# A change to a kernel

A Trainium2 kernel in raw Bass. Each change is traced through the code before it is run; then its result is given, and at the end why.

## The inputs

From the reference program:

~~~python
D_MODEL = 1024
BATCH = 1
SEQ = 256
DEPTH = 2
HEAD_DIM = 64
ROPE_THETA = 10000.0
EPS = 1e-6
Q_BLOCK = 128
A_HEADS = 4
MOBA_BLOCK = 256
MOBA_TOPK = 3
B_HEADS = 8
B_KV_HEADS = 2
WINDOW = 128
C_HEADS = 4
C_HALF = HEAD_DIM // 2
N_BRANCH = 3
D_FF = 2816
CONV_W = 3
A_W = A_HEADS * HEAD_DIM
B_QW = B_HEADS * HEAD_DIM
B_KVW = B_KV_HEADS * HEAD_DIM
C_W = C_HEADS * HEAD_DIM
IN_SIZES = (A_W, A_W, A_W, B_QW, B_KVW, B_KVW, C_W, C_W, C_W, N_BRANCH * D_MODEL)
IN_COLS = sum(IN_SIZES)
SPLIT_POINTS = tuple(np.cumsum(IN_SIZES)[:-1].tolist())
DEPTH_2 = 4
N_MIXERS = 3
RET_HEADS = 4
RET_DK = D_MODEL // RET_HEADS
RET_DV = 2 * RET_DK
RET_CHUNK = 128
GN_EPS = 1e-5
LRU_WIDTH = (5 * D_MODEL) // 4
LRU_BLOCKS = 10
LRU_BLOCK_DIM = LRU_WIDTH // LRU_BLOCKS
CONV_WIDTH = 4
LRU_C = 8.0
MLA_HEADS = 8
MLA_NOPE = 128
MLA_ROPE = 64
MLA_V = 128
MLA_Q_RANK = 384
MLA_KV_RANK = 256
ATTN_BLOCK = 128
D_FF_2 = 4 * D_MODEL
ROPE_BASE = 10000.0
LN_EPS = 1e-5
RMS_EPS = 1e-6
def setup_inputs(seed=0):
    out = dict(first_inputs(seed))
    for name, value in second_inputs(seed + 1).items():
        if name != "x":
            out[name + "_2"] = value
    return out
def setup_inputs(seed=0):
    import zlib
    import numpy as np
    out = dict(_drawn_inputs(seed))
    spreads = {}
    factors = {'qn_a': 8.0,
     'kn_a': 8.0,
     'qn_b': 8.0,
     'kn_b': 8.0,
     'sinks': 7.847,
     'qn_c': 4.759,
     'kn_c': 4.295,
     'subln': 4.365,
     'mlp_norm': 3.463,
     'conv_b': 5.791,
     'ret_gn_g_2': 8.0,
     'lru_conv_b_2': 8.0,
     'lru_b_a_2': 8.0,
     'lru_b_x_2': 8.0,
     'mla_q_norm_2': 8.0,
     'mla_kv_norm_2': 8.0,
     'mla_w_uq_2': 3.663}
    for name, (base, spread) in spreads.items():
        noise = np.random.default_rng([zlib.crc32(name.encode()), seed]).standard_normal(out[name].shape)
        drawn = base * np.exp(spread * noise) if base else spread * noise
        out[name] = __import__('jax').numpy.asarray(drawn.astype(out[name].dtype))
    for name, factor in factors.items():
        out[name] = (out[name] * factor).astype(out[name].dtype)
    return out
~~~

## The kernel

This version passes the check below. Parts that the changes do not touch are left out, as marked.

~~~python
from contextlib import ExitStack, contextmanager
import numpy as np
import concourse.bass as bass
from concourse import mybir
ALU = mybir.AluOpType
ACT = mybir.ActivationFunctionType
F32 = mybir.dt.float32
F32R = mybir.dt.float32r
I32 = mybir.dt.int32
AX = mybir.AxisListType.X
P = 128
S = 256
TT = S // P
# ... lines 14 to 20 stand in the diff
ALPHA = (2.0 * 4) ** 0.25
A_H, B_H, B_KV, C_H = 4, 8, 2, 4
# ... lines 23 to 37 left out
C_ID = 0
# ... lines 39 to 44 left out
C_INV = C_SS32 + TT * 32
C_LAM = C_INV + 2
C_ALL = C_LAM + DEPTH
PF_ATTN, PF_MLP, PF_CB, PF_CW = 0, 8, 16, 60
PF = 192
G_RET, G_LCW, G_LCB, G_BA, G_BX, G_LAM, G_QN, G_KN = 0, 32, 72, 82, 92, 102, 112, 115
G_ALL = 117
NORMS = 8
LN_G, LN_B = 0, NORMS * DT
T_QA, T_KA, T_QB, T_KB, T_QC, T_KC, T_SUB = 0, 64, 128, 192, 256, 288, 320
T_SINK, T_L = 384, 392
T_ALL = 520
def shape_constants():
# ... lines 58 to 65 left out
    for dim, cc, ss in ((HD, C_CC64, C_SS64), (32, C_CC32, C_SS32)):
        inv = (1.0 / (np.float32(10000.0) ** (np.arange(0, dim, 2, dtype=np.float32) / np.float32(dim)))).astype(np.float32)
        ang = np.arange(S, dtype=np.float32)[:, None] * inv[None, :]
# ... lines 69 to 76 left out
    c[:, C_INV + 1] = np.tile(inv, 4)
# ... lines 78 to 93 left out
    def at(self, turns, more=0):
# ... lines 95 to 128 left out
def plan():
    slots, banks, tabs, his = Ring(NSLOT), Ring(NBANK), Ring(1), Ring(1)
# ... lines 131 to 136 left out
    def bank(name, ns, hi=False):
        for n in ns:
            banks.take(name, n)
            if hi:
                his.take(name, n)
# ... lines 142 to 148 stand in the diff
            slot("w_in", [c])
# ... lines 150 to 204 left out
    def layer_norm(n):
        tabs.take("ln", n, weight=32)
        if n < 7:
            bank("ln", [(n, k) for k in range(4)], True)
# ... lines 209 to 222 left out
    def retention(n):
# ... lines 224 to 229 left out
        for h in range(4):
            bank(k + "o", [2 * h, 2 * h + 1])
            for c in (16 + 2 * h, 17 + 2 * h):
                slot(k + "w", [c])
# ... lines 234 to 239 stand in the diff
    mlp(0)
# ... lines 241 to 288 left out
def build(nc, I, out):
    slots, banks, tabs, his = plan()
    with ExitStack() as ctx:
        def sb(name, *shape, dt=F32):
            return ctx.enter_context(nc.sbuf_tensor(name, [P, *shape], dt))
# ... lines 294 to 299 left out
        x = sb("x", TT, D)
        xn = sb("xn", TT, D)
        spl = [sb(f"split{i}", 2 * DT * S, dt=F32R) for i in range(2)]
        con = sb("con", C_ALL)
        par = sb("par", DEPTH, PF)
# ... lines 305 to 315 stand in the diff
        acc = ctx.enter_context(nc.psum_tensor("acc", [P, TT, D], F32))
        def area(at, *shape):
            n = int(np.prod(shape))
            a = arena[:, at:at + n]
            if len(shape) == 2:
                return a.rearrange("p (a b) -> p a b", b=shape[1])
            if len(shape) == 3:
                return a.rearrange("p (a b c) -> p a b c", b=shape[1], c=shape[2])
            return a
        ident = con[:, C_ID:C_ID + P]
        causal = con[:, C_CAUSAL:C_CAUSAL + MAP]
# ... lines 327 to 337 stand in the diff
        v1 = area(3328, TT, QKV - ROPED)
# ... lines 339 to 391 left out
        slot_lo = [sem(f"slot_lo{r}") for r in range(NSLOT)]
# ... lines 393 to 399 stand in the diff
                 "ry_ready lru_nl lru_exp lru_ratio lru_root lru_gated lru_product lru_y kpe_copied mcT_ready ckv_squared ckv_var ckv_std cn_ready rope_w "
                 "mla_max mla_probs tab_full tab_free hi_out product_ready ln_var ln_std ln_scaled ln_gained turned_gained trig_ready stored").split()
        V = {n: sem(n) for n in names}
        block = ctx.enter_context(nc.Block())
        def full(eng, u, turns):
            eng.wait_ge(bank_full[u.r], u.uses.at(turns, 1))
# ... lines 406 to 415 left out
            def ahead(self, u, turns, last=None):
                self.upto(u.seq + AHEAD, turns, last)
# ... lines 418 to 424 left out
        def evacuated(eng, u, turns):
            eng.wait_ge(bank_read[u.r], u.uses.at(turns, 2))
        @block.sync
        def _(sp):
            def load(u, turns, *moves):
                sp.wait_ge(slot_lo[u.r], u.uses.at(turns, 1))
                for dst, src in moves:
                    sp.dma_start(dst, src).then_inc(slot_full[u.r], 16)
# ... lines 433 to 444 left out
            sp.dma_start(con[:, :], I["consts"]).then_inc(V["loaded"], 16)
            with sp.Fori(0, DEPTH) as L:
                t = {"L": L}
                def of(name):
# ... lines 449 to 454 stand in the diff
                put(slots["w_p", 3], t, rows(of("w_pc"), 0))
# ... lines 456 to 463 left out
                with sp.Fori(0, 4) as it:
                    for s in (1, 2):
                        step(s, {"L": L, "it": it}, it * 512)
                for s in (9, 10):
# ... lines 468 to 473 stand in the diff
                for k, w in enumerate(("ln_g_2", "ln_b_2")):
                    sp.dma_start(tab[:, k * D:(k + 1) * D],
                                 I[w][n // 2, n % 2, :].rearrange("(o d) -> o d", o=1).to_broadcast([P, D]))\
                        .then_inc(V["tab_full"], 16)
            def mlp(n):
                w1, w2 = I["mlp_w1_2"][n], I["mlp_w2_2"][n]
# ... lines 480 to 490 left out
            def retention(n):
# ... lines 492 to 495 left out
                sp.wait_ge(V["tab_free"], u.uses.at(t, 1))
                sp.dma_start(tab[:, 0:RH * MAP], I["decay"]).then_inc(V["tab_full"], 16)
# ... lines 498 to 538 left out
        def _(pe):
# ... lines 540 to 557 left out
            def wait(sem, value):
                flush()
                pe.wait_ge(sem, value)
# ... lines 561 to 566 left out
            def open_bank(u, turns):
                pe.wait_ge(bank_read[u.r], u.uses.at(turns, 1))
                return bank[u.r], bank_full[u.r]
# ... lines 570 to 638 left out
            def norm_transposes(us, turns, sem, count):
                opened = [None] * len(us)
                for tt in range(TT):
                    wait(sem, count + tt + 1)
# ... lines 643 to 658 left out
            pe.wait_ge(V["loaded"], 16)
            pe.wait_ge(V["rows_loaded"], ROWS_DMAS * 16)
            pe.wait_ge(V["zeroed"], 1)
            o, end = open_bank(banks["par", 0], {})
            for i in range(DEPTH):
# ... lines 664 to 673 stand in the diff
                    ab = pairs(m)
# ... lines 675 to 688 left out
            with pe.Fori(0, DEPTH) as L:
# ... lines 690 to 709 left out
                def probs(g, js, first):
# ... lines 711 to 714 left out
                    for j in range(len(js)):
                        src = sc1[:, g % 2, j if g < 3 else 2 * j, :]
# ... lines 717 to 759 left out
                for b, (ks, cs) in enumerate((((0, 1), (0,)), ((2, 3, 4, 5), (1, 2)), ((6, 7), (3,)))):
                    if b == 2:
                        wait(V["yc_ready"], L + 1)
# ... lines 763 to 778 left out
                def up(s, turns):
                    for gv in range(2):
                        two_tiles(slots["up", (s, gv)], banks["up", (s, gv)], turns,
# ... lines 782 to 787 stand in the diff
            in_sbuf("x0", t)
            def layer_norm(n):
                norm_transposes(normed(n), t, V["ln_scaled"], 2 * n)
# ... lines 791 to 796 left out
            def retention(n):
# ... lines 798 to 802 left out
                wait(V["rot_out"], (8, 19)[n])
# ... lines 804 to 926 left out
        def col(a, n=1):
            return stat[:, a:a + n]
# ... lines 929 to 938 left out
        LAM, LAM_E, NLAM, SUBG = 312, 314, 316, 320
# ... lines 940 to 942 left out
        PROD, JUNK = 512, 576
# ... lines 944 to 981 left out
        def _(act):
            A = nc.scalar.activation
            def copy(o, i, u, func=ACT.Copy, **kw):
                return A(o, i, func, **kw).then_inc(bank_read[u.r], 1)
            def split(u, turns):
                act.wait_ge(slot_full[u.r], u.fills.at(turns, u.weight))
                act.wait_ge(slot_free[u.r], u.uses.at(turns, 1))
                A(whi[u.r][:, 0:u.cols], raw[u.r][:, 0:u.cols], ACT.Copy).then_inc(slot_hi[u.r], 1)
            weights = Splitter(split)
            act.dma_start(posi[:, :], I["positions_2"].to_broadcast([P, S])).then_inc(V["pos_loaded"], 16)
            act.dma_start(x[:, :, :], I["x"][0].rearrange("(t p) d -> p t d", p=P)).then_inc(V["x_loaded"], 16)
            for i in range(DEPTH):
                taps = I["conv_w"][i].rearrange("j (f p) -> (j f) p", p=P)
                for dst, src in ((prows[0:8, i, 0, :], I["attn_norm"][i].rearrange("(f p) -> f p", p=P)),
                                 (prows[8:16, i, 0, :], I["mlp_norm"][i].rearrange("(f p) -> f p", p=P)),
                                 (prows[16:60, i, 0, :], I["conv_b"][i].rearrange("(f p) -> f p", p=P)),
# ... lines 998 to 1027 stand in the diff
                    act.wait_ge(V["x_ready"], count + tt + 1)
                    A(xn[:, tt, :], x[:, tt, :], ACT.Square, accum_out=col(N_SSQ + tt)).then_inc(V["x_squared"], 1)
                    act.wait_ge(V["var_ready"], count + tt + 1)
                    A(col(N_STD + tt), col(N_VAR + tt), ACT.Sqrt).then_inc(V["std_ready"], 1)
# ... lines 1032 to 1040 left out
            def exps(maxed, probs, g, turns, count, scale, sc, sink=False):
# ... lines 1042 to 1044 left out
                for tt in range(TT):
                    c0, c1 = tt * P, (2 * tt + 1) * P
                    for j in range(4):
                        s = sc[:, g % 2, j, c0:c1]
                        i = A(s, s, ACT.Exp, bias=sm(g, 1, tt, j), scale=scale, accum_out=sm(g, 2, tt, j))
                i.then_inc(V[probs], 1)
            def hi_part(name, k, o, turns):
                u = banks[name, k]
                full(act, u, turns)
# ... lines 1054 to 1064 stand in the diff
                    A(o, qk[:, :, c:c + n], ACT.Square).then_inc(V["qk_squared"], 1)
                for c in range(9):
# ... lines 1067 to 1073 left out
                        squares(tmab[0][:, :, 0:512], QA1, 512, (0, 1))
                    if c == 6:
# ... lines 1076 to 1081 stand in the diff
                    weights.ahead(slots["w_in", 9 + n], t)
                    u = banks["g", n]
                    full(act, u, t)
# ... lines 1085 to 1159 left out
            def layer_norm(n, last=False):
                roots_next()
                for tt in range(TT):
                    act.wait_ge(V["ln_var"], 2 * n + tt + 1)
                    A(col(LSTD + tt), col(LVAR + tt), ACT.Sqrt).then_inc(V["ln_std"], 1)
                if not last:
                    for k in range(4):
                        act.wait_ge(V["turned_gained"], 4 * n + k + 1)
                        A(hT[0][:, 2 * k:2 * k + 2, :], gained[:, k, :, :], ACT.Copy).then_inc(V["hi_out"], 1)
            def mlp(n):
                w1, w2 = f"w1_{n}", f"w2_{n}"
# ... lines 1171 to 1191 left out
            def retention(n):
# ... lines 1193 to 1195 left out
                for c in range(8, 16):
                    weights.ahead(slots[k + "w", c], t)
                    if n == 0 and c == 8:
                        act.wait_ge(V["softplus_in"], 1)
                        A(col(SPE, LT), col(SPA, LT), ACT.Exp, scale=-1.0).then_inc(V["softplus_exp"], 1)
                    copies(k + "w", c, rv[:, :, (c - 8) * 256:(c - 7) * 256])
                for h in range(RH):
                    weights.ahead(slots[k + "w", 16 + 2 * h], t)
                    act.wait_ge(V["gn_var"], 4 * n + h + 1)
                    A(col(LSTD, 2), col(LVAR, 2), ACT.Sqrt).then_inc(V["gn_std"], 1)
# ... lines 1206 to 1209 left out
                for i in range(8):
# ... lines 1211 to 1216 stand in the diff
            layer_norm(0)
# ... lines 1218 to 1236 left out
            for g in range(2):
# ... lines 1238 to 1241 left out
                act.drain()
                A(lr[:, fs, :], la[:, fs, :], ACT.Square).then_inc(V["lru_exp"], 1)
# ... lines 1244 to 1304 left out
        def _(dve):
            T, TS, TTO = nc.vector.tensor_copy, nc.vector.tensor_scalar, nc.vector.tensor_tensor
            STT, RED = nc.vector.scalar_tensor_tensor, nc.vector.tensor_reduce
            def d():
                dve.drain()
# ... lines 1310 to 1314 left out
            def lo_part(name, k, o, turns):
                u = banks[name, k]
                dve.wait_ge(V["hi_out"], his[name, k].uses.at(turns, 1))
                k = k if isinstance(k, int) else k[1]
# ... lines 1319 to 1348 stand in the diff
            full(dve, u, {})
            for i in range(DEPTH):
                o = bank[u.r][:, i * PF:(i + 1) * PF]
                T(par[:, i, 0:60], o[:, 0:60])
# ... lines 1353 to 1365 stand in the diff
                nc.vector.reciprocal(col(r, n), col(std, n))
# ... lines 1367 to 1370 left out
            def rms_norm(name, turns, count, gain, first, added=None):
                for tt in range(TT):
# ... lines 1373 to 1375 left out
                    TS(col(N_VAR + tt), col(N_SSQ + tt), 1.0 / D, EPS, ALU.mult, ALU.add).then_inc(V["var_ready"], 1)
# ... lines 1377 to 1381 left out
                    TS(xn[:, tt, :], x[:, tt, :], col(N_R + tt), None, ALU.mult).then_inc(V["xn_ready"], 1)
                weights.upto(first, turns)
                for k in range(4):
# ... lines 1385 to 1391 left out
                    i.then_inc(bank_read[u.r], 1)
            def masked_max(name, ms, turns, sc, g, mask, scale, maxed, sink=None):
                for j, m in enumerate(ms):
                    u = banks[name, m]
                    full(dve, u, turns)
                    TTO(sc[:, g % 2, j, :], bank[u.r][:, 0:MAP], mask, ALU.add).then_inc(bank_read[u.r], 1)
# ... lines 1398 to 1401 left out
                if sink is None:
                    TS(sm(g, 1), sm(g, 0), -scale, None, ALU.mult).then_inc(V[maxed], 1)
                else:
# ... lines 1405 to 1409 left out
                    TS(sm(g, 1), sm(g, 0), -1.0, None, ALU.mult)
# ... lines 1411 to 1413 left out
            def lo_hidden(h, turns, r):
# ... lines 1415 to 1439 stand in the diff
                        u = banks["qkv", c]
                        full(dve, u, t)
                        for c0, n, o, at in chunk_parts(c):
# ... lines 1443 to 1448 stand in the diff
                ks = col(K_SSQ, 68).rearrange("p (t h) -> p t h", t=TT)
# ... lines 1450 to 1456 left out
                TS(kv[:, :, 18:34], ks[:, :, 18:34], 1.0 / 32, EPS, ALU.mult, ALU.add).then_inc(V["qk_var"], 1)
# ... lines 1458 to 1473 left out
                for i in (1, 3, 5):
                    u = banks["qk", i]
                    full(dve, u, t)
                    T(qkT[:, 2 * i:2 * i + 2, :], bank[u.r][:, :].rearrange("p (a s) -> p a s", s=S))\
                        .then_inc(bank_read[u.r], 1)
# ... lines 1479 to 1482 left out
                def values(g, js):
# ... lines 1484 to 1489 left out
                    if g >= 3:
# ... lines 1491 to 1496 left out
                        for tt in range(TT):
                            c0, c1 = tt * P, (2 * tt + 1) * P
# ... lines 1499 to 1551 left out
                def lo_merged(f):
                    dve.wait_ge(V["hi_out"], his["merged", f].uses.at(t, 1))
                    TTO(mrgs[1][:, 2 * f:2 * f + 2, :], mrg[:, f, :].rearrange("p (a s) -> p a s", s=S),
                        f32(mrgs[0][:, 2 * f:2 * f + 2, :]), ALU.subtract).then_inc(V["merged"], 1)
                for b in range(3):
# ... lines 1557 to 1560 left out
                    for f in range(4):
# ... lines 1562 to 1565 left out
                        TTO((mt1 if b else mrg)[:, f, :], bank[u.r][:, :],
                            gat[:, 8 * b + 2 * f:8 * b + 2 * f + 2, :].rearrange("p a s -> p (a s)"),
                            ALU.mult).then_inc(bank_read[u.r], 1)
                        if b == 2:
                            d()
                            TTO(mrg[:, f, :], mrg[:, f, :], mt1[:, f, :], ALU.add).then_inc(V["merge_added"], 1)
                            if f:
                                lo_merged(f - 1)
                lo_merged(3)
                weights.ahead(slots["w_p", 3], t)
                for c in range(4):
                    weights.ahead(slots["w_out", c], t)
                rms_norm("n2", t, L * 4 + 2, PF_MLP, slots["up", (0, 0)].seq, L * 4)
                last = slots["down", 11].seq
                def step(s, turns, n):
                    for gv in range(2):
# ... lines 1582 to 1593 left out
                        i.then_inc(bank_read[u.r], 1)
# ... lines 1595 to 1607 left out
            def copies(name, k, dst):
                u = banks[name, k]
                full(dve, u, t)
                T(dst, bank[u.r][:, :].rearrange("p (a s) -> p a s", s=dst.shape[-1])).then_inc(bank_read[u.r], 1)
            def turn_x(name, keys):
                for k in keys:
                    lo_part(name, k, hT, t)
            def layer_norm(n, last=False):
                def variance(tt):
                    dve.wait_ge(V["acc_full"], 8 + 2 * n + tt + 1)
                    STT(out=xn[:, tt, :], in0=x[:, tt, :], scalar=ALPHA, in1=acc[:, tt, :], op0=ALU.mult, op1=ALU.add)
                    d()
                    for h in range(2):
                        nc.vector.bn_stats(col(BN + 12 * tt + 6 * h, 6), xn[:, tt, h * 512:(h + 1) * 512])
                    d()
                    nc.vector.bn_aggr(col(MV + 2 * tt, 2), col(BN + 12 * tt, 12))
                    d()
                    TS(col(LVAR + tt), col(MV + 2 * tt + 1), LN_EPS, None, ALU.add).then_inc(V["ln_var"], 1)
                def scaled(tt):
                    dve.wait_ge(V["ln_std"], 2 * n + tt + 1)
                    nc.vector.reciprocal(col(LR + tt), col(LSTD + tt))
                    d()
                    TS(xn[:, tt, :], xn[:, tt, :], col(MV + 2 * tt), col(LR + tt), ALU.subtract, ALU.mult)\
                        .then_inc(V["ln_scaled"], 1)
                variance(0)
                variance(1)
                scaled(0)
                scaled(1)
                if not last:
                    def lo(k):
                        dve.wait_ge(V["hi_out"], his["ln", (n, k)].uses.at(t, 1))
                        TTO(hT[1][:, 2 * k:2 * k + 2, :], gained[:, k, :, :], f32(hT[0][:, 2 * k:2 * k + 2, :]),
                            ALU.subtract).then_inc(bank_read[banks["ln", (n, k)].r], 1)
                    for k in range(4):
                        u = banks["ln", (n, k)]
                        full(dve, u, t)
                        for j in range(2):
                            f = n * DT + 2 * k + j
                            i = TS(gained[:, k, j, :], bank[u.r][:, j * S:(j + 1) * S],
                                   parl[:, LN_G + f:LN_G + f + 1], parl[:, LN_B + f:LN_B + f + 1], ALU.mult, ALU.add)
                        i.then_inc(V["turned_gained"], 1)
                        if k:
                            lo(k - 1)
                    lo(3)
                else:
                    d()
                dve.wait_ge(V["tab_full"], tabs["ln", n].fills.at(t, 32))
                TTO(x[:, 0, :], xn[:, 0, :], tab[:, 0:D], ALU.mult)
                d()
                TTO(x[:, 0, :], x[:, 0, :], tab[:, D:2 * D], ALU.add)
                dve.wait_ge(V["ln_gained"], n + 1)
                dve.drain().then_inc(V["x_ready"], 1)
                dve.drain().then_inc(V["tab_free"], 1)
            def mlp(n):
                w1, w2 = f"w1_{n}", f"w2_{n}"
                def step(s, turns):
# ... lines 1664 to 1667 left out
                    if s:
                        weights.ahead(slots[w2, s], turns)
                    lo_hidden(his[f"hid{n}", s], turns, s % 3)
                step(0, t)
                with dve.Fori(0, 4) as it, weights.loop(slots[w1, 1].seq, 6):
                    for s in (1, 2, 3):
                        step(s, {"it": it})
                for s in (13, 14, 15):
                    step(s, t)
                weights.ahead(slots[w2, 16], t)
            def project(name, n):
                for c in range(n):
                    weights.ahead(slots[name, c], t)
            def softplus():
                TS(col(SPZ, LT), parg[:, G_LAM:G_LAM + LT], -1.0, None, ALU.mult)
                d()
                TTO(col(SPA, LT), parg[:, G_LAM:G_LAM + LT], col(SPZ, LT), ALU.max).then_inc(V["softplus_in"], 1)
                dve.wait_ge(V["softplus_exp"], 1)
                TS(col(SPZ2, LT), col(SPE, LT), 2.0, None, ALU.add)
# ... lines 1687 to 1717 left out
            def retention(n):
# ... lines 1719 to 1733 left out
                for h in range(RH):
# ... lines 1735 to 1748 left out
                    for tt, u in enumerate(us):
                        TS(ro[:, tt, h * RDV:(h + 1) * RDV], bank[u.r][:, :], col(MV + 2 * tt), col(LR + tt),
                           ALU.subtract, ALU.mult).then_inc(bank_read[u.r], 1)
                    weights.ahead(slots[k + "w", 17 + 2 * h], t)
                weights.ahead(slots[k + "wo", 0], t)
                def lo(i):
                    dve.wait_ge(V["hi_out"], his[k + "t", i].uses.at(t, 1))
                    TTO(ryT[1][:, 2 * i:2 * i + 2, :], rg[:, 2 * i:2 * i + 2, :], f32(ryT[0][:, 2 * i:2 * i + 2, :]),
                        ALU.subtract).then_inc(V["ry_ready"], 1)
                for c in range(16, 24):
                    evacuated(dve, banks[k + "w", c], t)
                for i in range(8):
                    u = banks[k + "t", i]
                    full(dve, u, t)
                    for j in range(2):
                        f = 2 * i + j
                        last = STT(out=rg[:, f, :], in0=bank[u.r][:, j * S:(j + 1) * S],
                                   scalar=parg[:, G_RET + 16 * n + f:G_RET + 16 * n + f + 1], in1=rg[:, f, :],
                                   op0=ALU.mult, op1=ALU.mult)
                    last.then_inc(bank_read[u.r], 1)
                    if i:
# ... lines 1770 to 1775 stand in the diff
            layer_norm(0)
            mlp(0)
            layer_norm(1)
            for c in range(5):
                weights.ahead(slots["lw", c], t)
                u = banks["lw", c]
                dve.wait_ge(V["conv_scaled"], 44 + c + 1)
                for sh in (1, 2, 3):
                    for j in range(2):
                        f = 2 * c + j
                        tap = G_LCW + 10 * (3 - sh) + f
# ... lines 1787 to 1790 left out
                last.then_inc(bank_read[u.r], 1)
# ... lines 1792 to 1821 left out
            for g in range(2):
                fs = slice(5 * g, 5 * g + 5)
                dve.wait_ge(V["hi_out"], his["lru", g].uses.at(t, 1))
                TTO(lyT[1][:, fs, :], lr[:, fs, :], f32(lyT[0][:, fs, :]), ALU.subtract).then_inc(V["lru_y"], 1)
            project("lwo", 5)
            layer_norm(2)
            mlp(1)
            layer_norm(3)
            for c in range(2):
                weights.ahead(slots["mw", c], t)
            dve.wait_ge(V["ckv_squared"], 1)
            TS(col(C_VAR, 2), col(C_SSQ, 2), 1.0 / QR, EPS, ALU.mult, ALU.add)
            TS(col(C_VAR + 2, 2), col(C_SSQ + 2, 2), 1.0 / KVR, EPS, ALU.mult, ALU.add).then_inc(V["ckv_var"], 1)
# ... lines 1835 to 1843 left out
            for i in range(3):
# ... lines 1845 to 1850 left out
                last.then_inc(bank_read[u.r], 1)
            for f in range(3):
                n = 2 if f < 2 else 1
                dve.wait_ge(V["hi_out"], his["mc", f].uses.at(t, 1))
                TTO(mcT[1][:, 2 * f:2 * f + n, :], mcg[:, 2 * f:2 * f + n, :], f32(mcT[0][:, 2 * f:2 * f + n, :]),
                    ALU.subtract).then_inc(V["mcT_ready"], 1)
            for i in range(4):
                weights.ahead(slots["muq", i], t)
            def values_out(i):
# ... lines 1860 to 1862 left out
                T(mv[:, tt, g * 512:(g + 1) * 512], bank[u.r][:, :]).then_inc(bank_read[u.r], 1)
# ... lines 1864 to 1873 left out
            for g in range(2):
# ... lines 1875 to 1877 left out
                for tt in range(TT):
                    u = banks["my", 2 * g + tt]
                    full(dve, u, t)
                    TTO(y2[:, tt, g * 512:(g + 1) * 512].rearrange("p (h n) -> p h n", n=P),
                        bank[u.r][:, :].rearrange("p (h n) -> p h n", n=P), spread(sm(g, 4, tt), 4, P), ALU.mult)\
                        .then_inc(bank_read[u.r], 1)
            for i in range(4):
                lo_part("mt", i, yT2, t)
            project("mwo", 4)
            layer_norm(4)
            mlp(2)
            layer_norm(5)
            retention(1)
            layer_norm(6)
            mlp(3)
# ... lines 1893 to 1899 stand in the diff
                normed_rope(TTO, lambda: pool.drain(), QC1, 18, 16, 32, ((T_QC, 8), (T_KC, 8)), C_CC32, C_SS32, tmc)
# ... lines 1901 to 1916 left out
            def layer_norm(n):
                pool.wait_ge(V["ln_scaled"], 2 * n + 2)
                pool.wait_ge(V["tab_full"], tabs["ln", n].fills.at({}, 32))
                TTO(x[:, 1, :], xn[:, 1, :], tab[:, 0:D], ALU.mult)
                pool.drain()
                TTO(x[:, 1, :], x[:, 1, :], tab[:, D:2 * D], ALU.add).then_inc(V["ln_gained"], 1)
# ... lines 1923 to 1984 left out
~~~

## The check

Each version is built for the chip and then run in the instruction-level simulator with its race detector on. The run must end, and the outputs must be finite and agree with the reference within bounds. A version can fail by a data race, a semaphore race, a deadlock, NaN or inf, wrong values, a read of memory that it has not written, or a refusal by the build. The simulator fills memory that was never written with NaN and refuses most reads of bytes that still belong to an earlier tile.

## Change 1, to the kernel above

~~~diff
--- before.py
+++ after.py
@@ -14,7 +14,7 @@
 D = 1024
 DT = D // P
 DEPTH = 2
-ROWS_DMAS = 5 * DEPTH + 10
+ROWS_DMAS = 5 * DEPTH
 HD = 64
 EPS = 1e-6
 LN_EPS = 1e-5
@@ -142,7 +142,7 @@
     def slot(name, ns, cols=SLOT):
         for n in ns:
             slots.take(name, n, weight=16).cols = cols
-    bank("par", range(3))
+    bank("par", [0])
     with both("L", DEPTH):
         bank("n1", range(4), True)
         for c in range(9):
@@ -234,6 +234,7 @@
                 bank(k + "w", [c])
         bank(k + "t", range(8), True)
         slot(k + "wo", range(8))
+    bank("par", [1, 2])
     bank("x0", range(4), True)
     retention(0)
     layer_norm(0)
@@ -305,11 +306,12 @@
         parc = sb("parc", PF)
         parg = sb("parg", G_ALL)
         parl = sb("parl", P)
-        tok = sb("tok", DEPTH, T_ALL)
         tokc = sb("tokc", T_ALL)
         trig = sb("trig", 4, S)
         stat = sb("stat", 1024)
         posi = sb("posi", S, dt=I32)
+        posf, ang, whole = (sb(name, S) for name in ("posf", "ang", "whole"))
+        grow, lnrow = sb("grow", P), sb("lnrow", P)
         arena = sb("arena", 17408)
         zeros = sb("zeros", 512, dt=mybir.dt.bfloat16)
         bank = [ctx.enter_context(nc.psum_tensor(f"bank{r}", [P, 512], F32)) for r in range(NBANK)]
@@ -327,11 +329,6 @@
         band = con[:, C_BAND:C_BAND + MAP]
         cosr, sinr, cos4, sin4 = (trig[:, i, :] for i in range(4))
         prows = area(0, DEPTH, 2, P)
-        grow = area(512, P)
-        lnrow = area(640, P)
-        ang = area(1024, 4, S)
-        turn = area(2048, 4, S)
-        posf = area(3072, S)
         qk = area(0, TT, ROPED)
         sc1 = area(0, 2, 4, MAP)
         mt1 = area(0, 4, 512)
@@ -393,7 +390,7 @@
         slot_free = [sem(f"slot_free{r}") for r in range(NSLOT)]
         bank_full = [sem(f"bank_full{r}") for r in range(NBANK)]
         bank_read = [sem(f"bank_read{r}") for r in range(NBANK)]
-        names = ("loaded pos_loaded x_loaded rows_loaded tok_loaded zeroed angles_ready softplus_in softplus_exp lam_in lam_exp "
+        names = ("loaded pos_loaded x_loaded rows_loaded grows_loaded tok_loaded zeroed angles_ready softplus_in softplus_exp lam_in lam_exp "
                  "x_squared var_ready std_ready xn_ready qk_squared qk_var qk_std qk_scaled roped_ab roped_c "
                  "scores_max probs diff_ready yc_var yc_std yc_ready branches_added merge_added merged acc_full x_ready "
                  "conv_scaled silu_done hid_ready hid_used relu_done rot_out gn_var gn_std "
@@ -449,6 +446,13 @@
                     return I[name][bass.ds(L, 1)].rearrange("o a b -> (o a) b")
                 for c in range(21):
                     put(slots["w_in", c], t, columns(of("w_in"), c * 256))
+                    if c == 5:
+                        for at, n, name in ((T_QA, 64, "qn_a"), (T_KA, 64, "kn_a"), (T_QB, 64, "qn_b"), (T_KB, 64, "kn_b"),
+                                            (T_QC, 32, "qn_c"), (T_KC, 32, "kn_c"), (T_SUB, 64, "subln"), (T_SINK, 8, "sinks"),
+                                            (T_L, 32, "lam_q1"), (T_L + 32, 32, "lam_q2"), (T_L + 64, 32, "lam_k1"),
+                                            (T_L + 96, 32, "lam_k2")):
+                            sp.dma_start(tokc[:, at:at + n], I[name][bass.ds(L, 1)]
+                                          .to_broadcast([P, n])).then_inc(V["tok_loaded"], 16)
                 put(slots["w_p", 0], t, rows(of("w_pa"), 0))
                 put(slots["w_p", 1], t, rows(of("w_pb"), 0))
                 put(slots["w_p", 2], t, rows(of("w_pb"), 256))
@@ -468,6 +472,18 @@
                     step(s, t)
                 put(slots["down", 11], t, rows(of("w_down"), 10 * 256))
             t = {}
+            for at, n, src in ((G_RET, 32, I["ret_gn_g_2"].rearrange("n (f p) -> (n f) p", p=P)),
+                               (G_LCW, 40, I["lru_conv_w_2"][0].rearrange("j (f p) -> (j f) p", p=P)),
+                               (G_LCB, 10, I["lru_conv_b_2"].rearrange("n (f p) -> (n f) p", p=P)),
+                               (G_BA, 10, I["lru_b_a_2"].rearrange("n (f p) -> (n f) p", p=P)),
+                               (G_BX, 10, I["lru_b_x_2"].rearrange("n (f p) -> (n f) p", p=P)),
+                               (G_LAM, 10, I["lru_lam_2"].rearrange("n (f p) -> (n f) p", p=P)),
+                               (G_QN, 3, I["mla_q_norm_2"].rearrange("n (f p) -> (n f) p", p=P)),
+                               (G_KN, 2, I["mla_kv_norm_2"].rearrange("n (f p) -> (n f) p", p=P))):
+                sp.dma_start(grow[at:at + n, :], src).then_inc(V["grows_loaded"], 16)
+            for at, name in ((LN_G, "ln_g_2"), (LN_B, "ln_b_2")):
+                sp.dma_start(lnrow[at:at + NORMS * DT, :], I[name].rearrange("n i (f p) -> (n i f) p", p=P))\
+                    .then_inc(V["grows_loaded"], 16)
             def layer_norm(n):
                 u = tabs["ln", n]
                 sp.wait_ge(V["tab_free"], u.uses.at(t, 1))
@@ -664,10 +680,6 @@
                 nc.tensor.transpose(o[:, i * PF:i * PF + 64], prows[0:64, i, 0, :], ident[0:64, 0:64])
                 mm_t = nc.tensor.transpose(o[:, i * PF + 64:(i + 1) * PF], prows[:, i, 1, :], ident)
             mm_t.then_inc(end, 1)
-            o, end = open_bank(banks["par", 1], {})
-            nc.tensor.transpose(o[:, 0:G_ALL], grow[0:G_ALL, :], ident[0:G_ALL, 0:G_ALL]).then_inc(end, 1)
-            o, end = open_bank(banks["par", 2], {})
-            nc.tensor.transpose(o[:, 0:P], lnrow, ident).then_inc(end, 1)
             def softmax_scores(name, ms, turns, pairs):
                 for m in ms:
                     o, end = open_bank(banks[name, m], turns)
@@ -782,6 +794,11 @@
                                   [banks["n2", k] for k in range(4)] if (s, gv) == (0, 0) else ())
                 mlp_loop(t, 2, up, "down", L * 11)
             t = {}
+            wait(V["grows_loaded"], 10 * 16)
+            o, end = open_bank(banks["par", 1], {})
+            nc.tensor.transpose(o[:, 0:G_ALL], grow[0:G_ALL, :], ident[0:G_ALL, 0:G_ALL]).then_inc(end, 1)
+            o, end = open_bank(banks["par", 2], {})
+            nc.tensor.transpose(o[:, 0:P], lnrow[:, :], ident).then_inc(end, 1)
             wait(V["x_ready"], 10)
             for k in range(4):
                 transposes(banks["x0", k], t, x, 2 * k)
@@ -998,30 +1015,10 @@
                                  (prows[60:64, i, 0, :], taps[P:P + 4, :]),
                                  (prows[:, i, 1, :], taps[0:P, :])):
                     act.dma_start(dst, src).then_inc(V["rows_loaded"], 16)
-            for at, n, src in ((G_RET, 32, I["ret_gn_g_2"].rearrange("n (f p) -> (n f) p", p=P)),
-                               (G_LCW, 40, I["lru_conv_w_2"][0].rearrange("j (f p) -> (j f) p", p=P)),
-                               (G_LCB, 10, I["lru_conv_b_2"].rearrange("n (f p) -> (n f) p", p=P)),
-                               (G_BA, 10, I["lru_b_a_2"].rearrange("n (f p) -> (n f) p", p=P)),
-                               (G_BX, 10, I["lru_b_x_2"].rearrange("n (f p) -> (n f) p", p=P)),
-                               (G_LAM, 10, I["lru_lam_2"].rearrange("n (f p) -> (n f) p", p=P)),
-                               (G_QN, 3, I["mla_q_norm_2"].rearrange("n (f p) -> (n f) p", p=P)),
-                               (G_KN, 2, I["mla_kv_norm_2"].rearrange("n (f p) -> (n f) p", p=P))):
-                act.dma_start(grow[at:at + n, :], src).then_inc(V["rows_loaded"], 16)
-            for at, name in ((LN_G, "ln_g_2"), (LN_B, "ln_b_2")):
-                act.dma_start(lnrow[at:at + NORMS * DT, :], I[name].rearrange("n i (f p) -> (n i f) p", p=P))\
-                    .then_inc(V["rows_loaded"], 16)
-            for at, n, name in ((T_QA, 64, "qn_a"), (T_KA, 64, "kn_a"), (T_QB, 64, "qn_b"), (T_KB, 64, "kn_b"),
-                                (T_QC, 32, "qn_c"), (T_KC, 32, "kn_c"), (T_SUB, 64, "subln"), (T_SINK, 8, "sinks"),
-                                (T_L, 32, "lam_q1"), (T_L + 32, 32, "lam_q2"), (T_L + 64, 32, "lam_k1"),
-                                (T_L + 96, 32, "lam_k2")):
-                act.dma_start(tok[:, :, at:at + n], I[name].rearrange("(o l) d -> o l d", o=1)
-                              .to_broadcast([P, DEPTH, n])).then_inc(V["tok_loaded"], 16)
             for r in range(NBANK):
                 act.sem_inc(bank_read[r], 1)
             def roots_next():
                 A(col(JUNK), con[:, C_LAM:C_LAM + 1], ACT.Sqrt)
-            act.wait_ge(V["angles_ready"], 1)
-            A(trig[:, :, :], turn, ACT.Sin).then_inc(V["trig_ready"], 1)
             def rms_norm(name, turns, count, gain, first):
                 roots_next()
                 for tt in range(TT):
@@ -1054,11 +1051,10 @@
                 k = k if isinstance(k, int) else k[1]
                 A(o[0][:, 2 * k:2 * k + 2, :], bank[u.r][:, :].rearrange("p (a s) -> p a s", s=S), ACT.Copy)\
                     .then_inc(V["hi_out"], 1)
+            act.wait_ge(V["loaded"], 16)
             with act.Fori(0, DEPTH) as L:
                 t = {"L": L}
                 rms_norm("n1", t, L * 4, PF_ATTN, slots["w_in", 0].seq)
-                act.wait_ge(V["lam_in"], L + 1)
-                A(col(LAM_E, 2), col(LAM, 2), ACT.Exp).then_inc(V["lam_exp"], 1)
                 def squares(o, c, n, chunks):
                     for k in chunks:
                         evacuated(act, banks["qkv", k], t)
@@ -1076,6 +1072,8 @@
                         squares(tmab[1][:, :, :], QB1, 640, (3, 4, 5))
                     if c == 8:
                         squares(tmc[0][:, :, :], QC1, 512, (6, 7))
+                act.wait_ge(V["lam_in"], L + 1)
+                A(col(LAM_E, 2), col(LAM, 2), ACT.Exp).then_inc(V["lam_exp"], 1)
                 act.wait_ge(V["qk_var"], L + 1)
                 A(col(K_STD, 68), col(K_VAR, 68), ACT.Sqrt).then_inc(V["qk_std"], 1)
                 def gate(n):
@@ -1211,6 +1209,8 @@
                     evacuated(act, banks[k + "t", i], t)
                     A(ryT[0][:, 2 * i:2 * i + 2, :], rg[:, 2 * i:2 * i + 2, :], ACT.Copy).then_inc(V["hi_out"], 1)
                 project(k + "wo", 8)
+            act.wait_ge(V["angles_ready"], 1)
+            A(trig[:, :, :], trig[:, :, :], ACT.Sin).then_inc(V["trig_ready"], 1)
             weights.upto(slots["r0w", 0].seq, t)
             turn_x("x0", range(4))
             retention(0)
@@ -1319,30 +1319,6 @@
                 TTO(o[1][:, 2 * k:2 * k + 2, :], bank[u.r][:, :].rearrange("p (a s) -> p a s", s=S),
                     f32(o[0][:, 2 * k:2 * k + 2, :]), ALU.subtract).then_inc(bank_read[u.r], 1)
             nc.vector.memset(zeros[:, :], 0.0).then_inc(V["zeroed"], 1)
-            dve.wait_ge(V["pos_loaded"], 16)
-            dve.wait_ge(V["loaded"], 16)
-            T(posf, posi[:, :])
-            d()
-            for i in range(4):
-                TS(ang[:, i, :], posf, con[:, C_INV + i // 2:C_INV + i // 2 + 1], None, ALU.mult)
-            d()
-            for i in range(4):
-                TS(turn[:, i, :], ang[:, i, :], float(1 / (2 * np.pi)), 0.25 if i % 2 == 0 else 0.0, ALU.mult, ALU.add)
-            d()
-            magic = 1.5 * 2.0 ** 23
-            TS(turn, turn, magic, None, ALU.add)
-            d()
-            TS(turn, turn, -magic, None, ALU.add)
-            c1 = 6.28125
-            c2 = float(np.floor((2 * np.pi - c1) * 2 ** 20) / 2 ** 20)
-            for c in (c1, c2, 2 * np.pi - c1 - c2):
-                d()
-                STT(out=ang, in0=turn, scalar=-float(c), in1=ang, op0=ALU.mult, op1=ALU.add)
-            d()
-            for i in (0, 2):
-                TS(ang[:, i, :], ang[:, i, :], float(np.pi / 2), None, ALU.add)
-            d()
-            TS(turn, ang, 3.1415925, -3.1415925, ALU.min, ALU.max).then_inc(V["angles_ready"], 1)
             dve.wait_ge(V["x_loaded"], 16)
             dve.sem_inc(V["x_ready"], TT)
             u = banks["par", 0]
@@ -1353,13 +1329,6 @@
                 T(par[:, i, 60:188], o[:, 64:192])
                 last = T(par[:, i, 188:192], o[:, 60:64])
             last.then_inc(bank_read[u.r], 1)
-            u = banks["par", 1]
-            full(dve, u, {})
-            T(parg[:, :], bank[u.r][:, 0:G_ALL]).then_inc(bank_read[u.r], 1)
-            u = banks["par", 2]
-            full(dve, u, {})
-            T(parl[:, :], bank[u.r][:, 0:P]).then_inc(bank_read[u.r], 1)
-            d()
             def rstd(ssq, var, std, r, n, denom, eps, ready, rooted, count):
                 TS(col(var, n), col(ssq, n), 1.0 / denom, eps, ALU.mult, ALU.add).then_inc(V[ready], 1)
                 dve.wait_ge(V[rooted], count)
@@ -1415,25 +1384,11 @@
                 dve.wait_ge(V["hi_out"], h.uses.at(turns, 1))
                 TTO(hid[1][:, r, :, :], hq[:, r, :, :], f32(hid[0][:, r, :, :]), ALU.subtract)\
                     .then_inc(V["hid_ready"], 1)
-            dve.wait_ge(V["tok_loaded"], 16 * 12)
             with dve.Fori(0, DEPTH) as L:
                 t = {"L": L}
                 T(parc[:, :].rearrange("p (o n) -> p o n", o=1), par[:, bass.ds(L, 1), :])
                 d()
                 rms_norm("n1", t, L * 4, PF_ATTN, slots["w_in", 0].seq)
-                T(tokc[:, :].rearrange("p (o n) -> p o n", o=1), tok[:, bass.ds(L, 1), :])
-                T(col(SUBG + 32), con[:, bass.ds(L + C_LAM, 1)])
-                d()
-                TTO(col(PROD, 64), tokc[:, T_L:T_L + 64], tokc[:, T_L + 64:T_L + 128], ALU.mult)
-                TS(col(SUBG + 33), col(SUBG + 32), -1.0, 1.0, ALU.mult, ALU.add)
-                d()
-                RED(col(LAM, 2), col(PROD, 64).rearrange("p (a n) -> p a n", a=2), AX, ALU.add)\
-                    .then_inc(V["lam_in"], 1)
-                TS(tokc[:, T_SUB:T_SUB + 64], tokc[:, T_SUB:T_SUB + 64], col(SUBG + 33), None, ALU.mult)
-                dve.wait_ge(V["lam_exp"], L + 1)
-                TTO(col(NLAM), col(LAM_E + 1), col(LAM_E), ALU.subtract)
-                d()
-                TTO(col(NLAM), col(NLAM), col(SUBG + 32), ALU.subtract)
                 for c in range(9):
                     weights.ahead(slots["w_in", c], t)
                     if c % 2:
@@ -1443,6 +1398,19 @@
                             i = T(o[:, :, at:at + n],
                                   bank[u.r][:, :].rearrange("p (t n) -> p t n", t=TT)[:, :, c0:c0 + n])
                         i.then_inc(bank_read[u.r], 1)
+                dve.wait_ge(V["tok_loaded"], (L + 1) * (16 * 12))
+                T(col(SUBG + 32), con[:, bass.ds(L + C_LAM, 1)])
+                d()
+                TTO(col(PROD, 64), tokc[:, T_L:T_L + 64], tokc[:, T_L + 64:T_L + 128], ALU.mult)
+                TS(col(SUBG + 33), col(SUBG + 32), -1.0, 1.0, ALU.mult, ALU.add)
+                d()
+                RED(col(LAM, 2), col(PROD, 64).rearrange("p (a n) -> p a n", a=2), AX, ALU.add)\
+                    .then_inc(V["lam_in"], 1)
+                TS(tokc[:, T_SUB:T_SUB + 64], tokc[:, T_SUB:T_SUB + 64], col(SUBG + 33), None, ALU.mult)
+                dve.wait_ge(V["lam_exp"], L + 1)
+                TTO(col(NLAM), col(LAM_E + 1), col(LAM_E), ALU.subtract)
+                d()
+                TTO(col(NLAM), col(NLAM), col(SUBG + 32), ALU.subtract)
                 def gates_ahead(*ns):
                     for n in ns:
                         weights.ahead(slots["w_in", 9 + n], t)
@@ -1770,6 +1738,13 @@
                         lo(i - 1)
                 lo(7)
                 project(k + "wo", 8)
+            u = banks["par", 1]
+            full(dve, u, {})
+            T(parg[:, :], bank[u.r][:, 0:G_ALL]).then_inc(bank_read[u.r], 1)
+            u = banks["par", 2]
+            full(dve, u, {})
+            T(parl[:, :], bank[u.r][:, 0:P]).then_inc(bank_read[u.r], 1)
+            d()
             weights.upto(slots["r0w", 0].seq, t)
             turn_x("x0", range(4))
             retention(0)
@@ -1893,7 +1868,33 @@
             layer_norm(7, True)
         @block.gpsimd
         def _(pool):
-            TTO, T = nc.gpsimd.tensor_tensor, nc.gpsimd.tensor_copy
+            TTO, T, TS = nc.gpsimd.tensor_tensor, nc.gpsimd.tensor_copy, nc.gpsimd.tensor_scalar
+            pool.wait_ge(V["pos_loaded"], 16)
+            pool.wait_ge(V["loaded"], 16)
+            T(posf[:, :], posi[:, :])
+            magic = 1.5 * 2.0 ** 23
+            c1 = 6.28125
+            c2 = float(np.floor((2 * np.pi - c1) * 2 ** 20) / 2 ** 20)
+            for i in range(4):
+                pool.drain()
+                TS(ang[:, :], posf[:, :], con[:, C_INV + i // 2:C_INV + i // 2 + 1], None, ALU.mult)
+                pool.drain()
+                turns = trig[:, i, :]
+                TS(turns, ang[:, :], float(1 / (2 * np.pi)), 0.25 if i % 2 == 0 else 0.0, ALU.mult, ALU.add)
+                for c in (magic, -magic):
+                    pool.drain()
+                    TS(turns, turns, c, None, ALU.add)
+                for c in (c1, c2, 2 * np.pi - c1 - c2):
+                    pool.drain()
+                    TS(whole[:, :], turns, -float(c), None, ALU.mult)
+                    pool.drain()
+                    TTO(ang[:, :], ang[:, :], whole[:, :], ALU.add)
+                if i % 2 == 0:
+                    pool.drain()
+                    TS(ang[:, :], ang[:, :], float(np.pi / 2), None, ALU.add)
+                pool.drain()
+                i = TS(turns, ang[:, :], 3.1415925, -3.1415925, ALU.min, ALU.max)
+            i.then_inc(V["angles_ready"], 1)
             with pool.Fori(0, DEPTH) as L:
                 t = {"L": L}
                 pool.wait_ge(V["qk_scaled"], L + 1)
~~~

### Trace

1. Hunks in order:
   - `ROWS_DMAS` becomes `5 * DEPTH`.
   - In `plan`, `par` 1 and 2 move behind the layer loop, before `x0`.
   - `tok` goes; `posf`, `ang`, `whole`, `grow`, `lnrow` become own SBUF tensors, and their arena views go.
   - Semaphore `grows_loaded` is added.
   - SP loads `tokc` inside the loop at `c == 5`, and `grow`/`lnrow` after the loop.
   - PE's two `par` transposes move behind the loop.
   - ACT drops those loads and the early Sin, gains a wait on `loaded`, runs the lambda Exp after the nine chunks, and runs Sin in place on `trig` before retention.
   - DVE loses the angle block, moves the `parg`/`parl` copies behind the loop, and moves the lambda block behind the chunk loop.
   - Pool computes the angles.

2. `rows_loaded`. Each `i` issues `prows[0:8]`, `[8:16]`, `[16:60]`, `[60:64]` and `[:, i, 1, :]`: five DMAs. Two trips give 10 × 16 = 160, which equals `ROWS_DMAS*16`. The transposes read `prows[0:64, i, 0, :]` and all of `prows[:, i, 1, :]`, exactly what is written.

3. `grow` and `lnrow`. The eight pieces start at 0, 32, 72, 82, 92, 102, 112, 115 with sizes 32, 40, 10, 10, 10, 10, 3, 2, and end at 117 = `G_ALL`. `lnrow` takes 64 rows at 0 and 64 at 64. That makes ten DMAs, and PE has `wait(V["grows_loaded"], 10 * 16)`. The transpose reads `grow[0:G_ALL, :]` only. No unwritten row is read. The buffers are no longer in the arena, so loading them without a preceding wait touches nobody else's bytes.

4. Could the late transposes deadlock? SP reaches these DMAs after its last put, `down` 11, which waits only for the low split of that slot's earlier occupant, which DVE makes inside the layer loop. PE then fills `par` 1 and 2, and DVE copies them right after its loop, before `turn_x`. PE's `x_ready` wait of 10 is 2 + 4 × 2 from earlier code. The plan takes `par` 1, 2, then `x0`, the order PE opens them in. Nothing in this chain waits on something later.

5. Does the shifted bank start break the ring? One bank precedes the loop instead of three, and three plus the loop still precede `x0`. Every printed use goes through `u.r` and `u.uses.at`. The body of `Ring` and its treatment of loops are left out; the printed lines fix no absolute bank number.

6. `tokc` in trip L=0: twelve DMAs × 16 = 192, and DVE waits `(L + 1) * (16 * 12)` = 192. Columns 0 to 391 and 392 to 519 are covered by the listed pieces (64×4, 32, 32, 64, 8, 32×4 = 520). DVE's first printed read, `TTO(col(PROD, 64), ...)`, follows the wait. Pool's read in `normed_rope` follows `qk_scaled`, which DVE raises later.

7. `tokc` in trip L=1: can the DMA overwrite while L=0 still reads? Before the twelve DMAs SP performs `put(slots["w_in", 5], ...)`, which waits `slot_lo` for the slot's previous occupant. `NSLOT` is left out, but between the attention reads of L=0 and this slot stand the `w_p`, `w_out`, `up` and `down` weights, well over thirty uses. A ring that deep would not fit beside the 68 KiB arena at 8 KiB or more per raw slot. So the awaited split lies late in DVE's L=0 or in its L=1 stream, behind the attention; Pool's reads precede the `qk` banks DVE consumed. This also orders the L=1 increments behind DVE's wait for 192, so 384 is met only by the second batch. That closes both the data and the semaphore question.

8. The lambda handshake. DVE evacuates its chunks, raises `lam_in`, then waits `lam_exp`. ACT gets there after nine chunks and squares, which wait for `evacuated` banks that ACT and DVE drain in their chunk loops, which finish before the handshake. Then ACT waits `qk_var`, which DVE raises afterwards. No cycle. On DVE, `SUBG+32`, `SUBG+33`, `PROD` and `NLAM` are each separated from their reader by `d()`; LAM_E by `lam_exp`. `LAM` is not rewritten until L=1, after ACT's read signalled `lam_exp`. The `K_` column numbers are left out; the reductions writing them follow this block in DVE order.

9. Waits that left with removed blocks. DVE lost `loaded`: it now reaches `con` after `full(dve, u, {})` on `par` 0, and PE waited `loaded` before that transpose. ACT lost the ordering it had through `angles_ready`: `roots_next` reads `con`, and the new `act.wait_ge(V["loaded"], 16)` stands before the loop. DVE's wait on `pos_loaded` moved to Pool, the only remaining reader of `posi`. Arena bytes of `prows` are overwritten by `qk` only after DVE has seen `par` 0 full.

10. Pool's angles. The Trainium skill's GPSIMD page warns that consecutive Pool instructions are no barrier between cores; here each core touches its own partitions, and each dependent pair has `pool.drain()` between, including the loop's top. Trip 0: `ang` = pos × inv, `turns` = turns + 0.25, magic add and subtract round it, three subtractions through `whole`, plus π/2, clamp into `trig[:, 0]`. Trip 1 omits the π/2 and the 0.25; trips 2 and 3 use the second inverse column. The product with 6.28125 is exact for these small integers, so splitting the fused step costs no meaningful accuracy. Rebinding `i` happens after its last use in the trip; at the end it is the last clamp, and earlier clamps precede drains. All operands are SBUF, so the no-PSUM rule is met.

11. Sin in place. ACT waits `angles_ready` = 1 before reading `trig`. Readers in retention are in omitted lines; their input `hT` comes from ACT copies issued after Sin, and the `trig_ready` increment remains. No DVE or Pool wait on it is printed before their layer loops, so moving it late blocks nobody visible.

12. `parg` and `parl` are copied before `d()` and before any retention work. ACT's later uses follow DVE signals such as `softplus_in`.

13. Space: minus 4160 bytes for `tok`, plus 3 × 1024 + 2 × 512 = 4096. The total shrinks by 64 bytes per partition.

14. Weighing: no fault was found on the printed lines. The riskiest access is the L=1 overwrite of `tokc`, closed by the `slot_lo` wait in the put of `w_in` 5. The remaining doubt is the hidden ring arithmetic. The forecast is that the version passes.

Verdict before the run: it passes the check (chance of passing: 84 in 100).

### Result

The version failed with a data race.

~~~text
RaceCondition: Single-core race (core 0)
READ(par) without proper synchronization with prior op WRITE(par) which is DVE instruction #2, but this READ is only synchronized with DVE instructions through #1.
Prior Instruction I-12413 : DVE TensorCopy wait:S[bank_full0]>=1 out=[dt.float32@par_set:[[384, 128], [1, 60]]] in=[dt.float32@bank0_set:[[512, 128], [1, 60]]] 
Current Instruction I-12424 : DVE TensorCopy out=[dt.float32@parc_set:[[192, 128], [1, 192]]] in=[dt.float32@par_set:R[DVE_tmp_12429][[384, 128], [1, 192]]] 
~~~

## Trying a fix

The message says that the DVE copy into `parc` reads `par` while the DVE copy that writes 60 columns of `par`, DVE instruction #2, is not known to be complete; the reader is synchronized only through #1. By the code #1 is the memset of `zeros`, and #2 is `T(par[:, i, 0:60], o[:, 0:60])` at `i` 0. Before the change, the `d()` after the `parl` copy stood between these copies and the loop. The hunk that moved the `par` 1 and 2 block behind the loop took that `d()` along. On the printed lines nothing then drains before `T(parc...)`, and program order on one engine is not completion. A repair can drain after all six `par` writes; one `d()` before the loop covers both trips. The other moved blocks print drains before their dependent reads.

~~~diff
--- before.py
+++ after.py
@@ -1330,4 +1330,5 @@
                 last = T(par[:, i, 188:192], o[:, 60:64])
             last.then_inc(bank_read[u.r], 1)
+            d()
             def rstd(ssq, var, std, r, n, denom, eps, ready, rooted, count):
                 TS(col(var, n), col(ssq, n), 1.0 / denom, eps, ALU.mult, ALU.add).then_inc(V[ready], 1)
~~~

The added `d()` follows the last of the six `par` copies and precedes the first read of `par` in the loop, so every write is complete in both trips. It waits on no other engine and changes no semaphore count or buffer size. The remaining risk is a fault that this early stop hid, above all the reuse of `tokc` in the second trip, which rests on the left-out ring depth. Passing is likely. Chance of passing: 83 in 100.

The patched version passed the check.

The pass confirms that a drain between the `par` copies and the `parc` copy cures the fault; the patched version was not run on a chip. The patch gives up no part of the change. Directly before `with dve.Fori(0, DEPTH) as L:` would serve too. The cause's "The other moved blocks print drains before their dependent reads" is too broad: after `TTO(col(NLAM), col(NLAM), col(SUBG + 32), ALU.subtract)` no drain is printed before its reader, which is left out.

## Why change 1 failed

Program order on DVE does not order a read after an earlier write: the Trainium skill's VectorE page says that the pipeline flush does not make a same-engine read-after-write safe. In the passing kernel the `d()` after the `parl` copy protected the `parc` copy as well, though it stood there for `parg` and `parl`.

On a chip (not run), the trip L=0 reads row 0, and three copies for row 1 follow row 0's last write. That page measured that one intervening DVE op removes the staleness, so harm from this pair is unlikely.

The trace in hindsight. Step 9 is incomplete. It lists "Waits that left with removed blocks" but follows only semaphore waits: `loaded`, `pos_loaded` and `angles_ready`. The `d()` after the `parl` copy is an ordering line too, and it was never tested at its old place. Step 12 saw that `d()` at its new place and stopped there. Reading DVE's stream from `last = T(par[:, i, 188:192], o[:, 60:64])` to the `parc` copy shows no `d()` left, while the loop's own first `d()` stands after that read.

Two smaller claims were too broad. Step 8 says `NLAM` is separated from its reader by `d()`; the final subtraction into `col(NLAM)` has no printed drain after it before the left-out reader. Step 7 says that it closes the question of `tokc`, but `NSLOT`, how far the splits run ahead and the later readers of `tokc` stand in left-out lines, so the printed lines make its conclusion likely and do not prove it. The check found no race there in the patched version.

To carry over. When a block is moved off an engine's stream, list its drains as well as its semaphore waits, and check which earlier writes on that engine each drain separated from later reads at the old place.
